# A change to a kernel

A Trainium2 kernel in raw Bass. Each change is traced through the code before it is run; then its result is given, and at the end why.

## The inputs

From the reference program:

~~~python
D_MODEL = 1024
BATCH = 1
SEQ = 512
DEPTH = 2
CHUNK = 64
HEAD_DIM = 64
ROPE_THETA = 10000.0
EPS = 1e-6
NEG = -1e30
SWA_WINDOW = 128
SWA_CHUNKS = SWA_WINDOW // CHUNK
SWA_Q_HEADS = 8
SWA_KV_HEADS = 2
SWA_GROUP = SWA_Q_HEADS // SWA_KV_HEADS
SWA_WIDTH = SWA_Q_HEADS * HEAD_DIM
SWA_KV_WIDTH = SWA_KV_HEADS * HEAD_DIM
SSM_WIDTH = 256
SSM_GROUP_CH = 16
SSM_GROUPS = SSM_WIDTH // SSM_GROUP_CH
SSM_STATE = 64
SSM_DT_MIN = 1e-3
SSM_DT_MAX = 1e-1
FOX_HEADS = 4
FOX_WIDTH = FOX_HEADS * HEAD_DIM
FOX_BLOCK = 128
MIX_WIDTH = SWA_WIDTH + SSM_WIDTH + FOX_WIDTH
D_FF = 2816
IN_SIZES = (SWA_WIDTH, SWA_KV_WIDTH, SWA_KV_WIDTH, SSM_WIDTH, FOX_WIDTH, FOX_WIDTH, FOX_WIDTH, FOX_HEADS)
IN_WIDTH = sum(IN_SIZES)
IN_SPLITS = tuple(int(s) for s in np.cumsum(IN_SIZES)[:-1])
MIX_SPLITS = (SWA_WIDTH, SWA_WIDTH + SSM_WIDTH)
kernel_name = "hymba_swa_s5_fox_macaron_trunk"
~~~

The reference program's inputs, by name, type and shape:

~~~text
x: float32 [1, 512, 1024]
norm_gains: float32 [2, 6, 1024]
ffn1_gate: float32 [2, 1024, 2816]
ffn1_up: float32 [2, 1024, 2816]
ffn1_down: float32 [2, 2816, 1024]
w_in: float32 [2, 1024, 1796]
swa_sinks: float32 [2, 8]
ssm_lambda_re: float32 [2, 16, 64]
ssm_lambda_im: float32 [2, 16, 64]
ssm_log_dt: float32 [2, 16]
ssm_b_re: float32 [2, 16, 64, 16]
ssm_b_im: float32 [2, 16, 64, 16]
ssm_c_re: float32 [2, 16, 16, 64]
ssm_c_im: float32 [2, 16, 16, 64]
ssm_d: float32 [2, 256]
ssm_glu_w: float32 [2, 256, 256]
ssm_glu_b: float32 [2, 256]
fox_f_bias: float32 [2, 4]
mix_norm_gain: float32 [2, 1024]
w_out: float32 [2, 1024, 1024]
ffn2_gate: float32 [2, 1024, 2816]
ffn2_up: float32 [2, 1024, 2816]
ffn2_down: float32 [2, 2816, 1024]
~~~

## The kernel

This version passes the check below. Parts that the changes do not touch are left out, as marked.

~~~python
from contextlib import ExitStack
import numpy as np
import concourse.bass as bass
from concourse import mybir
F32 = mybir.dt.float32
F32R = mybir.dt.float32r
BF16 = mybir.dt.bfloat16
I32 = mybir.dt.int32
ALU = mybir.AluOpType
ACT = mybir.ActivationFunctionType
AX = mybir.AxisListType
P = 128
SEQ = 512
# ... lines 14 to 17 left out
KD = D_MODEL // P
KF = D_FF // P
# ... lines 20 to 33 left out
NCH = SEQ // CL
# ... lines 35 to 43 left out
RAW_SLOTS, SPLIT_SLOTS = 4, 2
N_GU, N_DOWN, N_IN, N_OUT = 2 * KF, 2 * KD, 16, KD
U_GU1 = 0
U_DOWN1 = U_GU1 + N_GU
U_IN = U_DOWN1 + N_DOWN
U_OUT = U_IN + N_IN
U_GU2 = U_OUT + N_OUT
U_DOWN2 = U_GU2 + N_GU
U_LAYER = U_DOWN2 + N_DOWN
# ... lines 53 to 55 left out
X_SIG, X_QA, X_ROT = 2, 3, 4
assert all(u % RAW_SLOTS == 0 for u in (U_DOWN1, U_IN, U_OUT, U_GU2, U_DOWN2, U_LAYER))
# ... lines 58 to 61 left out
N_COLS = len(COLS)
N_AHEAD = TILE["vc0"]
IN_BANK0 = (0, 6, 8)
IN_BANK1 = (1, 7) + tuple(range(N_AHEAD, N_COLS))
CUM0 = 96
ITEMS = [("swa", j, None, i, list(range(max(0, i - 1), i + 1))) for j in range(SWA_PAIRS) for i in range(TOK)]
ITEMS += [("fox", h // 2, h, i, list(range(i + 1))) for h in range(FOX_HEADS) for i in range(TOK)]
N_ITEMS = len(ITEMS)
N_PAIRS = SWA_PAIRS + FOX_PAIRS
def units_of(m):
    return (m, 1) if m < TILE["fc"] else (m, 2) if m == TILE["fc"] else (m + 1, 1)
def bank_of(m):
    if m in IN_BANK0:
        return 0, IN_BANK0.index(m)
    if m in IN_BANK1:
        return 1, IN_BANK1.index(m)
    return {2: 2, 3: 3, 4: 5, 5: 6}[m], None
def gu_slot(u):
    return (0, X_SIG, 1, X_QA)[u] if u < 4 else u % 2
def in_slot(u):
    return (0, X_SIG, X_QA, X_QA, 1)[u] if u < 5 else (u + 1) % 2
# ... lines 83 to 89 stand in the diff
    pi = s % 3
    half = pi == 1 and i in (2, 3)
    slot = in_slot(i) if pi == 1 else gu_slot(i)
    since = ((2, 4, 3, 4, 5, 5, 2) if pi == 1 else (2, 4, 3, 4, 4, 3))[i]
    return (s // 3) * U_LAYER + STAGE_UNIT[pi] + i, slot, KD // 2 * (half and i == 3), KD // 2 if half and i == 2 else KD, since
def third(s):
    return (2, 3) if s % 3 == 1 else (2,)
def fourth(s):
    return 4 if s % 3 == 1 else 3
def last_item(pr):
    return (pr + 1) * TOK if pr < SWA_PAIRS else SWA_PAIRS * TOK + (pr - SWA_PAIRS + 1) * 2 * TOK
K_ID, K_CAUSAL, K_SWA, K_COS, K_SIN = 0, 128, 256, 512, 1024
K_ALL = 1536
R_GAIN, R_MIX, R_GLUB = 0, 96, 112
R_A = 116
# ... lines 105 to 121 left out
def build(nc, x, norm_gains, ffn1_gate, ffn1_up, ffn1_down, w_in, swa_sinks, lam_re, lam_im, log_dt,
# ... lines 123 to 129 left out
    with ExitStack() as ctx:
        def sb(name, shape, dt=F32):
            return ctx.enter_context(nc.sbuf_tensor(name, shape, dt))
        def sem(name):
            return ctx.enter_context(nc.semaphore(name))
        hT = sb("hT", [P, KD, SEQ])
        xl = sb("xl", [P, KD, SEQ], F32R)
        with ExitStack() as alias:
            yF = alias.enter_context(nc.sbuf_tensor("yF", [P, KD, SEQ], F32))
        xh = sb("xh", [P, KD, SEQ], F32R)
        raw = sb("raw", [P, RAW_SLOTS, KH, P])
        wh = sb("wh", [P, SPLIT_SLOTS, KH, P], F32R)
# ... lines 142 to 165 left out
        with ExitStack() as inside:
            Hh = inside.enter_context(nc.sbuf_tensor("Hh", [P, KF, SEQ], F32R))
            Hl = inside.enter_context(nc.sbuf_tensor("Hl", [P, KF, SEQ], F32R))
        with ExitStack() as setup:
            def at(name, shape):
                return setup.enter_context(nc.sbuf_tensor(name, shape, F32))
# ... lines 172 to 195 left out
        with ExitStack() as alias:
            yM = alias.enter_context(nc.sbuf_tensor("yM", [P, KD, SEQ], F32))
        kz = sb("kz", [P, 4, SEQ])
        with ExitStack() as alias:
            cmat = alias.enter_context(nc.sbuf_tensor("cmat", [P, 2, ST, P], F32))
# ... lines 201 to 207 left out
        yB = sb("yB", [P, 2, SEQ])
        sb("tmat_rest", [P, 2, SEQ])
        with ExitStack() as alias:
            whr = alias.enter_context(nc.sbuf_tensor("whr", [P, KD, P], F32R))
            wlr = alias.enter_context(nc.sbuf_tensor("wlr", [P, KD, P], F32R))
        rot = sb("rot", [P, 4, SEQ])
        gst = sb("gst", [P, 2, SEQ])
        hst = sb("hst", [P, 2, SEQ])
        u8 = sb("u8", [P, GROUPS, NCH])
        prob = sb("prob", [P, PROBS, SEQ])
        probT = sb("probT", [P, 2, SEQ])
        gluw = sb("gluw", [P, 2, 2 * P])
        branch_r = [hst[:, 0, :], hst[:, 1, :], gst[:, 0, :]]
        ps = [ctx.enter_context(nc.psum_tensor(f"ps{b}", [P, SEQ], F32)) for b in range(8)]
# ... lines 222 to 228 stand in the diff
        w_hi = sem("weight_hi_ready")
        w_split = sem("weight_split_ready")
        unit_done = sem("unit_multiplied")
        gu_free = sem("gate_up_banks_free")
        si_v = sem("silu_step_by_vector")
        si_a = sem("silu_step_by_scalar")
        h_full = sem("ffn_inside_ready")
        h_hi = sem("ffn_inside_hi_ready")
        h_lo = sem("ffn_inside_split_ready")
        sq_rdy = sem("square_of_output_ready")
        yv = sem("gained_output_ready")
        yn = sem("normed_output_ready")
        y_used = sem("output_bank_used")
        post_sum = sem("post_norm_sum_ready")
# ... lines 243 to 253 left out
        x_hi = sem("input_tile_hi_ready")
        x_rdy = sem("input_tile_split_ready")
# ... lines 256 to 289 left out
        proj_free = [sem(f"projection_bank{i}_free") for i in range(2)]
# ... lines 291 to 310 left out
        s_exp = sem("score_exp_ready")
# ... lines 312 to 322 left out
        br_r = sem("branch_rstd_ready")
# ... lines 324 to 329 left out
        def w_high(slot, k0, k1):
            return wh[:, slot, k0:k1, :] if slot < SPLIT_SLOTS else (whx, whq, whr)[slot - SPLIT_SLOTS][:, k0:k1, :]
        def w_low(slot, k0, k1):
            return wl[:, slot, k0:k1, :] if slot < SPLIT_SLOTS else (wlx, wlq, wlr)[slot - SPLIT_SLOTS][:, k0:k1, :]
        def w_tile(high, slot, k):
            return (w_high if high else w_low)(slot, k, k + 1).rearrange("p a n -> p (a n)")
        @block.sync
        def _(sp):
# ... lines 338 to 350 left out
            def load(n, slot, dst, src):
                sp.wait_ge(w_split, n + 1)
                sp.sem_inc(sp_gate, 1)
                sp.dma_start(dst, src).then_inc(landed[slot], 16)
            def columns(w, l, c0):
                return w[bass.ds(l, 1), :, c0].rearrange("a (k p) f -> p (a k) f", p=P)
            def ffn_loads(l, base_gu, base_down, gate, up, down):
                with sp.Fori(0, KF // 2) as j:
                    for i in range(4):
                        load(l * U_LAYER + j * 4 + base_gu + i, i, raw[:, i, 0:KD, :],
                             columns((gate, up)[i % 2], l, bass.ds(j * (2 * P) + (i // 2) * P, P)))
                with sp.Fori(0, KD // 2) as j:
                    for i in range(4):
                        rows = slice((i % 2) * KH * P, (i % 2 + 1) * KH * P)
                        load(l * U_LAYER + j * 4 + base_down + i, i, raw[:, i, :, :],
                             down[bass.ds(l, 1), rows, bass.ds(j * (2 * P) + (i // 2) * P, P)]
                             .rearrange("a (k p) f -> p (a k) f", p=P))
            def mixer_params(l):
                sp.wait_ge(y_used, l * (3 * KD) + KD + 2)
                sp.dma_start(view2(cosr[:, :, :]), const[:, K_COS:K_ALL]).then_inc(m_load, 16)
                sp.dma_start(gluw[:, :, :], glu_w[bass.ds(l, 1)].rearrange("a (k p) n -> p (a k) n", p=P)).then_inc(m_load, 16)
            for l in range(DEPTH):
                ffn_loads(l, U_GU1, U_DOWN1, ffn1_gate, ffn1_up, ffn1_down)
                for m, (_, c0) in enumerate(COLS):
# ... lines 375 to 378 left out
                    for h in range(nu):
                        u = u0 + h
                        load(l * U_LAYER + U_IN + u, u % 4, raw[:, u % 4, 0:nk, :],
                             w_in[bass.ds(l, 1), h * nk * P:(h + 1) * nk * P, c0:c0 + P]
                             .rearrange("a (k p) f -> p (a k) f", p=P))
                with sp.Fori(0, N_OUT // 4) as j:
                    for i in range(4):
                        load(l * U_LAYER + j * 4 + U_OUT + i, i, raw[:, i, 0:KD, :],
# ... lines 387 to 394 left out
        def _(pe):
            pe.sem_inc(unit_done, SPLIT_SLOTS)
            pe.wait_ge(s_in, 16 * 8)
            pe.wait_ge(s_in2, 16)
            for k in range(KD):
                if k == 7:
                    pe.wait_ge(h_new, 1)
                for t in range(TOK):
                    mm = pe.transpose(ps[1 + k % 7][:, t * P:(t + 1) * P],
                                      yF[:, 2 * t + k // 4, (k % 4) * P:(k % 4 + 1) * P], ident[:, :])
                mm.then_inc(s_xt, 1)
                if k == 0:
                    pe.wait_ge(s_set, 1)
                    pe.transpose(ps[0][:, 0:R_A], sig[0:R_A, 0, 0:P], ident[0:R_A, 0:R_A]).then_inc(s_set2, 1)
                    pe.transpose(ps[0][:, P:P + R_B], sig[0:R_B, 1, 0:P], ident[0:R_B, 0:R_B]).then_inc(s_set2, 1)
            def three(bank, slot, kw, kx, first, last):
                pe.matmul(bank, w_tile(True, slot, kw), xh[:, kx, :], start=first, stop=False)
                pe.matmul(bank, w_tile(True, slot, kw), xl[:, kx, :], start=False, stop=False)
                return pe.matmul(bank, w_tile(False, slot, kw), xh[:, kx, :], start=False, stop=last)
            def unit_x(n, slot, bank, k0=0, nk=KD):
                pe.wait_ge(w_split, n + RAW_SLOTS + 1)
# ... lines 416 to 436 stand in the diff
                    if step == len(FIRST) - 2:
                        pre_norm(s)
                    for u in us_:
                        if u not in seen:
                            seen.add(u)
                            pe.wait_ge(w_split, cols[u][0] + RAW_SLOTS + 1)
                    for k in ks:
                        pe.wait_ge(x_hi, xn * KD + k + 1)
                        for u in us_:
                            bank = ps[u][:, :]
                            pe.matmul(bank, w_tile(True, cols[u][1], k), xh[:, k, :], start=(k == 0), stop=False)
                            pe.matmul(bank, w_tile(False, cols[u][1], k), xh[:, k, :], start=False, stop=False)
                        pe.wait_ge(x_rdy, xn * KD + k + 1)
                        for u in us_:
                            mm = pe.matmul(ps[u][:, :], w_tile(True, cols[u][1], k), xl[:, k, :], start=False, stop=(k == KD - 1))
                            if k == KD - 1:
                                mm.then_inc(unit_done, cols[u][2])
# ... lines 454 to 456 left out
            def post_norm(dn):
                pe.wait_ge(y_used, dn + KD + 1)
# ... lines 459 to 461 left out
            def ssm_matrix(l, step):
                if step >= 2:
                    pe.wait_ge(z_ev, l * STEPS + step - 1)
                bank = ps[SET_BANK[step % 2]]
                if step == 0:
                    pe.wait_ge(z_bc, (l + 1) * (16 * 9))
                    for ri in range(2):
                        for T in range(2):
                            mm = pe.transpose(bank[:, (ri * 2 + T) * P:(ri * 2 + T + 1) * P], cnat[:, ri, T, :], ident[:, :])
                elif step <= 4:
                    pe.wait_ge(z_vd, l * 12 + 6)
                    ri, th = (step - 1) // 2, (step - 1) % 2
                    for t in range(4):
                        mm = pe.transpose(bank[:, t * P:(t + 1) * P],
                                          bbd[:, ri, th * 4 + t, :, :].rearrange("p i c -> p (i c)"), ident[:, :])
                else:
                    pe.wait_ge(z_ev, l * STEPS + step)
                    for t in range(ST):
                        for ri in range(2):
                            for h in range(2):
                                r = slice(64 * h, 64 * h + 64)
                                mm = pe.matmul(ps[SET_BANK[h]][:, t * 16:t * 16 + 16],
                                               bbd[r, ri, t, :, :].rearrange("p i c -> p (i c)"),
                                               cT[r, ri, t, :], start=(ri == 0), stop=(ri == 1), skip_group_check=True)
                                if t == ST - 1 and ri == 1 and h == 0:
                                    mm.then_inc(g_mm, 1)
                mm.then_inc(z_mm, 1)
            def ffn(l, base_gu, base_down, f_ffn, d_base):
                pi = 2 * f_ffn
                tiles = l * (2 * KF) + f_ffn * KF
                n0 = l * U_LAYER + base_gu
                pe.wait_ge(gu_free, tiles + 2)
                first_four([(n0 + i, gu_slot(i), 1) for i in range(4)], l * 4 + STAGE_X[pi], l * 3 + pi)
                for u in range(4, 8):
                    if u == 6:
                        pe.wait_ge(pre_r, l * 3 + pi + 1)
                    unit_x(n0 + u, gu_slot(u), ps[2 * gu_pair(u // 2) + u % 2][:, :])
                def four(j, step_of, first=False):
                    for i in range(4):
                        if i % 2 == 0:
                            pe.wait_ge(gu_free, tiles + 3 + i // 2 if first else j * 2 + (tiles + i // 2 + 1))
                        unit_x(j * 4 + (n0 + i), gu_slot(4 + i), ps[2 * (i // 2) + i % 2][:, :])
# ... lines 504 to 515 left out
                def down_pair(j, peeled):
                    for i in range(4):
                        n = j * 4 + (l * U_LAYER + base_down + i)
                        if i % 2 == 0:
                            pe.wait_ge(y_used, j * 2 + (l * (3 * KD) + d_base + i // 2 + 1))
                        pe.wait_ge(w_split, n + RAW_SLOTS + 1)
                        if peeled and i < 2:
                            pe.wait_ge(h_lo, l * (2 * KF) + f_ffn * KF + (i + 1) * KH)
                        bank = ps[DOWN[i // 2]][:, :]
                        slot = down_slot(i)
                        for k in range(KH):
                            f = (i % 2) * KH + k
                            pe.matmul(bank, wh[:, slot, k, :], Hh[:, f, :], start=(f == 0), stop=False)
                            pe.matmul(bank, wh[:, slot, k, :], Hl[:, f, :], start=False, stop=False)
                            mm = pe.matmul(bank, wl[:, slot, k, :], Hh[:, f, :], start=False, stop=(f == KF - 1))
                        mm.then_inc(unit_done, 1)
# ... lines 532 to 535 left out
            def mixer(l):
                base = l * U_LAYER + U_IN
                def bank_free(m):
                    b, place = bank_of(m)
                    if place is not None:
                        pe.wait_ge(proj_free[b], l * len((IN_BANK0, IN_BANK1)[b]) + place + 1)
                def project(m):
# ... lines 543 to 545 left out
                    for h in range(nu):
                        unit_x(base + u0 + h, in_slot(u0 + h), ps[b][:, :], h * (KD // nu), KD // nu)
                def project_half(m, half):
                    b, place = bank_of(m)
                    u = units_of(m)[0]
                    if half == 0:
                        bank_free(m)
                        pe.wait_ge(w_split, base + u + RAW_SLOTS + 1)
                    for k in range(half * (KD // 2), (half + 1) * (KD // 2)):
                        mm = three(ps[b][:, :], in_slot(u), k, k, k == 0, k == KD - 1)
                    if half:
                        mm.then_inc(unit_done, 1)
                def values(v):
                    pe.wait_ge(vt_rdy, l * 3 + v + 1)
                    if v:
                        pe.wait_ge(pt_rdy, l * N_ITEMS + VALUES_AT[v] - LAG_T + 1)
                    for t in range(TOK):
                        mm = pe.transpose(ps[PT_BANK][:, t * P:(t + 1) * P], vT[:, t * P:(t + 1) * P], ident[:, :])
                    mm.then_inc(vt_mm, 1)
                def ssm_in():
# ... lines 566 to 568 left out
                    for t in range(ST):
                        for h in range(2):
                            for ri in range(2):
                                mm = pe.matmul(ps[BU_BANK[ri]][64 * h:64 * h + 64, t * NCH:(t + 1) * NCH],
                                               vmat[:, ri, t, 64 * h:64 * h + 64], u8[:, 2 * t + h, :],
                                               start=True, stop=True, skip_group_check=True)
                    mm.then_inc(bu_mm, 1)
# ... lines 576 to 585 left out
                def ssm_out():
                    pe.wait_ge(hs_rdy, l + 1)
                    for t in range(ST):
                        for ri in range(2):
                            for h in range(2):
                                r = slice(64 * h, 64 * h + 64)
                                mm = pe.matmul(ps[Y_BANK[h]][:, t * NCH + 1:(t + 1) * NCH], cmat[r, ri, t, :],
                                               hst[r, ri, t * NCH:(t + 1) * NCH - 1],
                                               start=False, stop=(ri == 1), skip_group_check=True)
                                if t == ST - 1 and ri == 1:
                                    mm.then_inc(sy_mm if h else o_mm, 1)
                def scores(n):
                    kind, j, h, i, keys = ITEMS[n]
                    g = l * N_ITEMS + n
                    if n >= 2:
                        pe.wait_ge(s_exp, g - 1)
                    bank = ps[S_BANK[n % 2]]
                    k0, nk = keys[0] * P, len(keys) * P
                    if kind == "swa":
                        if i == 0:
                            pe.wait_ge(qk_rdy, l * (1 + SWA_PAIRS) + 2 + j)
                        for a in range(2):
                            o = bank[:, a * 2 * P:a * 2 * P + nk]
                            pe.matmul(o, qa[:, j, i * P:(i + 1) * P], kz[:, 2 * (j // 2) + a, k0:k0 + nk],
                                      start=True, stop=False, skip_group_check=True)
                            mm = pe.matmul(o, identb[:, :], maskb[:, 3 * P - nk:3 * P],
                                           start=False, stop=True, skip_group_check=True)
                    else:
# ... lines 614 to 616 left out
                        pe.matmul(bank[:, 0:nk], qf[0:HD + 2, h, i * P:(i + 1) * P], kf[0:HD + 2, h, k0:k0 + nk],
                                  start=True, stop=False, skip_group_check=True)
                        mm = pe.matmul(bank[:, nk - P:nk], identb[:, :], maskb[:, 0:P],
                                       start=False, stop=True, skip_group_check=True)
                    mm.then_inc(s_mm, 1)
                def turn(n):
                    kind, j, h, i, keys = ITEMS[n]
                    g = l * N_ITEMS + n
# ... lines 625 to 631 left out
                    for a in range(2 if kind == "swa" else 1):
                        for b in range(len(keys)):
                            mm = pe.transpose(ps[PT_BANK][:, c * P:(c + 1) * P],
                                              prob[:, n % PROBS, a * 2 * P + b * P:a * 2 * P + (b + 1) * P], ident[:, :])
                            c += 1
                    mm.then_inc(pt_mm, 1)
                def attend(n):
                    kind, j, h, i, keys = ITEMS[n]
                    g = l * N_ITEMS + n
                    pe.wait_ge(pt_rdy, g + 1)
                    pr = j if kind == "swa" else SWA_PAIRS + j
                    if n == 0:
                        pe.wait_ge(proj_free[0], (l + 1) * len(IN_BANK0) + 1)
# ... lines 645 to 647 left out
                    for a in (range(2) if kind == "swa" else [h % 2]):
                        for b, kt in enumerate(keys):
# ... lines 650 to 653 left out
                            mm = pe.matmul(ps[PV_BANK][64 * a:64 * a + 64, i * P:(i + 1) * P], v,
# ... lines 655 to 657 left out
                    mm.then_inc(pv_mm, 1)
                def branch_sum(b):
                    pe.wait_ge(b_add, l * 4 + (3, 4)[b])
                    if b == 0:
                        pe.wait_ge(bu_free, l + 1)
                    else:
                        pe.wait_ge(gl_lg, l * 2 + 1)
                    pe.matmul(ps[BRANCH[b][0]][:, :], ones[:, :], acc[:, :], start=True, stop=True).then_inc(b_mm, 1)
                def fox_sum(d):
                    pe.wait_ge(b_sq, l * KD + d + 1)
                    pe.matmul(ps[BRANCH[2][0]][:, :], ones[:, :], sq[:, d % 2, :], start=(d == 6), stop=(d == 7)).then_inc(b_mm, 1)
                def glu():
                    pe.wait_ge(y_ld, (l + 1) * 16)
                    for m in range(2):
                        for k in range(2):
# ... lines 673 to 678 stand in the diff
                           l * 4 + STAGE_X[1], l * 3 + 1)
                for m in range(4, N_AHEAD):
                    project(m)
                    if m == SSM_IN_AHEAD:
                        ssm_in()
                    if m == TILE["va"] + 2:
                        values(0)
                for s in range(N_ITEMS + LAG_PV):
                    if s == SSM_OUT_AT - 2:
                        ssm_direct()
                    if s == SSM_OUT_AT:
                        ssm_out()
                    if s < N_ITEMS:
                        scores(s)
                    if s in PROJECT_AT:
                        project_half(PROJECT_AT[s], 0)
                    if s - 1 in PROJECT_AT:
                        project_half(PROJECT_AT[s - 1], 1)
                    if LAG_T <= s < N_ITEMS + LAG_T:
                        turn(s - LAG_T)
                    if s >= LAG_PV:
                        attend(s - LAG_PV)
                    if s in VALUES_AT:
# ... lines 702 to 723 stand in the diff
                mixer(l)
                ffn(l, U_GU2, U_DOWN2, 1, 2 * KD)
            for half in range(2):
                pe.wait_ge(h_new, KD + DEPTH * 3 * KD - (4 if half == 0 else 0))
                for t in range(TOK):
                    for k in range(4):
                        mm = pe.transpose(ps[2 * t + half][:, k * P:(k + 1) * P],
                                          hT[:, 4 * half + k, t * P:(t + 1) * P], ident[:, :])
                    mm.then_inc(s_row, 1)
        @block.scalar
        def _(act):
            for k in range(KD):
                act.wait_ge(s_xt, k + 1)
                act.activation(hT[:, k, :], ps[1 + k % 7][:, :], ACT.Copy).then_inc(h_new, 1)
            act.activation(maskb[:, :], full[:, 0, 0:K_COS - K_CAUSAL], ACT.Copy).then_inc(act_c, 1)
# ... lines 739 to 749 left out
            def split(n, q, slot4, slot, nk, occupant=2, k0=0):
                act.wait_ge(landed[slot4], q * 16 + 16)
                act.wait_ge(unit_done, n + SPLIT_SLOTS + 1 - occupant)
                act.activation(w_high(slot, k0, nk), raw[:, slot4, 0:nk - k0, :], ACT.Copy).then_inc(w_hi, 1)
            def split_unit(n, slot, nk=KD, occupant=2, k0=0):
                split(n, n // 4, n % 4, slot, nk, occupant, k0)
            def split_ahead(s, i):
                n, slot, k0, k1, since = ahead(s, i)
                split_unit(n, slot, k1, since, k0)
# ... lines 759 to 770 left out
            def pre_norm(s):
                l, pi = s // 3, s % 3
                for d in range(KD):
                    act.wait_ge(h_new, s * KD + d + 1)
                    act.activation(xh[:, d, :], hT[:, d, :], ACT.Copy,
                                   scale=prm[:, bass.ds(l * 48 + STAGE_GAIN[pi] * KD + d, 1)]).then_inc(x_hi, 1)
# ... lines 777 to 784 left out
            def square_out(dn, last_unit, bank):
                act.wait_ge(unit_done, last_unit + SPLIT_SLOTS + 1)
                act.wait_ge(y_used, dn + 1)
                act.activation(sq[:, bank % 2, :], ps[bank][:, :], ACT.Square).then_inc(sq_rdy, 1)
            def ssm_matrix(l, step):
                act.wait_ge(z_mm, l * STEPS + step + 1)
                bank = ps[SET_BANK[step % 2]]
                if step == 0:
                    for ri in range(2):
                        for h in range(2):
                            r = slice(64 * h, 64 * h + 64)
                            src = bank[r, ri * 2 * P:(ri + 1) * 2 * P].rearrange("p (t g c) -> p t g c", g=2, c=16)
                            last = act.activation(cT[r, ri, :, :], src[:, :, h, :], ACT.Copy, scale=-1.0 if ri else 1.0)
                            last.then_inc(z_ev if ri and h else act_c, 1)
                elif step <= 4:
# ... lines 800 to 803 left out
                    act.activation(evict[:, step % 2, :], bank[:, :], ACT.Copy).then_inc(z_ev, 1)
# ... lines 805 to 810 left out
            def ffn(l, base_gu, base_down, f_ffn, d_base):
# ... lines 812 to 825 left out
                n0 = l * U_LAYER + base_gu
                for f in range(4):
                    if f >= 2:
                        split_unit(n0 + 6 + f, gu_slot(6 + f))
                    sigmoid(tiles + f)
                    if f < 2:
                        split_unit(n0 + 6 + f, gu_slot(6 + f))
                    if f == 0:
                        act.wait_ge(unit_done, n0 + 3 + SPLIT_SLOTS + 1)
                    high(tiles + f, f % 2, bass.ds(f, 1))
                def four(j, step_of, i0=0, free=None):
                    for i in range(i0, 4):
# ... lines 838 to 856 left out
                def down_pair(j, peeled):
                    for i in range(4):
                        n = j * 4 + (l * U_LAYER + base_down + i)
                        split(n, j + (l * U_LAYER + base_down) // 4, i, down_slot(i), KH)
# ... lines 861 to 863 left out
                        if i % 2 == 1 and not (peeled and i == 1):
                            square_out(j * 2 + (l * (3 * KD) + d_base + i // 2 - 1), n - 2, DOWN[1 - i // 2])
# ... lines 866 to 872 left out
                square_out(l * (3 * KD) + d_base + KD - 1, l * U_LAYER + base_down + N_DOWN - 1, DOWN[1])
            def mixer(l):
                base = l * U_LAYER + U_IN
                def swap(m, r):
                    act.wait_ge(unit_done, base + units_of(m)[0] + SPLIT_SLOTS + 1)
# ... lines 878 to 896 left out
                for u in range(5, N_AHEAD + 3):
                    if u > 6:
                        split_unit(base + u, in_slot(u))
# ... lines 900 to 907 left out
                def exps(n):
                    kind, j, h, i, keys = ITEMS[n]
                    act.wait_ge(s_max, l * N_ITEMS + n + 1)
                    nk = len(keys) * P
                    b = n % PROBS
                    if kind == "swa":
# ... lines 914 to 918 left out
                        for a in range(2):
                            act.activation(stat[:, b, 4 + a:5 + a],
                                           sinks[:, bass.ds(l, 1), 2 * j + a:2 * j + a + 1].rearrange("p a h -> p (a h)"),
                                           ACT.Exp, bias=stat[:, b, a:a + 1]).then_inc(s_exp if a else act_c, 1)
                    else:
                        act.activation(prob[:, b, 0:nk], ps[S_BANK[n % 2]][:, 0:nk], ACT.Exp,
                                       bias=stat[:, b, 0:1], accum_out=stat[:, b, 2:3]).then_inc(s_exp, 1)
                def turned(n):
                    kind, j, h, i, keys = ITEMS[n]
                    g = l * N_ITEMS + n
# ... lines 929 to 933 left out
                def pair_out(pr):
                    act.wait_ge(pv_mm, l * N_ITEMS + last_item(pr))
# ... lines 936 to 956 left out
                def branch_root(b):
                    bank, _, _, width = BRANCH[b]
# ... lines 959 to 962 left out
                    root(ps[bank][:, :], width, branch_r[b], br_ln, l * 3 + b + 1, br_r)
                def x_high(d):
                    act.wait_ge(x_full, l * KD + d + 1)
                    act.activation(xh[:, d, :], full[:, d % 2, :], ACT.Copy).then_inc(x_hi, 1)
                for s in range(N_ITEMS + LAG_PV):
                    if LAG_T <= s < N_ITEMS + LAG_T:
                        turned(s - LAG_T)
                    if s < N_ITEMS:
# ... lines 971 to 976 left out
                    if s - 2 in PROJECT_AT and PROJECT_AT[s - 2] + 2 < N_COLS:
                        u = units_of(PROJECT_AT[s - 2] + 2)[0]
                        split_unit(base + u, in_slot(u))
# ... lines 980 to 985 left out
                                           ACT.Copy).then_inc(y0_rdy, 1)
                    if s in SQUARE_AT:
                        square(SQUARE_AT[s])
                    if s - 1 in GELU_AT:
                        T = GELU_AT.index(s - 1)
                        act.wait_ge(gl_v, l * 6 + 2 * T + 1)
                        sigmoid_of(sig[:, 1, :], 2.0 * GELU_C, l * 12 + 3 * T)
                    if s in (20, 21):
                        m = s - 20
                        act.wait_ge(gl_lg, l * 2 + m + 1)
                        sigmoid_of(gst[:, m, :], 1.0, l * 12 + 6 + 3 * m)
                    if s == 22:
                        branch_root(0)
                    if s == 27:
# ... lines 1000 to 1026 stand in the diff
            for l in range(DEPTH):
                pre_norm(l * 3)
                ffn(l, U_GU1, U_DOWN1, 0, 0)
                post_norm(l * 3)
                pre_norm(l * 3 + 1)
                mixer(l)
                post_norm(l * 3 + 1)
                pre_norm(l * 3 + 2)
                ffn(l, U_GU2, U_DOWN2, 1, 2 * KD)
                post_norm(l * 3 + 2)
            for half in range(2):
                for t in range(TOK):
                    act.wait_ge(s_row, half * TOK + t + 1)
                    if half == 0 and t == 0:
                        act.wait_ge(h_new, KD + DEPTH * 3 * KD)
                    act.activation(yF[:, 2 * t + half, :], ps[2 * t + half][:, :], ACT.Copy).then_inc(s_rowc, 1)
        @block.vector
        def _(dve):
# ... lines 1045 to 1050 left out
            dve.sem_inc(w_split, RAW_SLOTS)
            dve.sem_inc(gu_free, 2)
            dve.sem_inc(y_used, 2)
            dve.sem_inc(proj_free[0], 1)
            dve.sem_inc(proj_free[1], 1)
# ... lines 1056 to 1110 left out
            def low(n, slot4, slot, nk, k0=0):
                dve.wait_ge(w_hi, n + 1)
                V.tensor_tensor(w_low(slot, k0, nk), raw[:, slot4, 0:nk - k0, :],
                                w_high(slot, k0, nk).bitcast(F32), ALU.subtract).then_inc(w_split, 1)
            def low_unit(n, slot, nk=KD, k0=0):
                low(n, n % 4, slot, nk, k0)
            def low_ahead(s, i):
                n, slot, k0, k1, _ = ahead(s, i)
                low_unit(n, slot, k1, k0)
            def x_low(s, d):
                l, pi = s // 3, s % 3
                dve.wait_ge(x_hi, (l * 4 + STAGE_X[pi]) * KD + d + 1)
                V.scalar_tensor_tensor(xl[:, d, :], hT[:, d, :], prm[:, bass.ds(l * 48 + STAGE_GAIN[pi] * KD + d, 1)],
                                       xh[:, d, :].bitcast(F32), ALU.mult, ALU.subtract).then_inc(x_rdy, 1)
# ... lines 1125 to 1132 left out
            def out_last(l, dn, y, d, half, bank, which):
                dve.wait_ge(sq_rdy, dn + 1)
                V.tensor_scalar(y, ps[bank][:, :], prm[:, bass.ds(l * 48 + which * KD + d, 1)], half,
                                ALU.mult, ALU.mult).then_inc(yv, 1)
                dve.wait_ge(yv, dn + 1)
                dve.sem_inc(y_used, 1)
            def out_tile(l, dn, y, d, half, bank, which, first):
                dve.wait_ge(sq_rdy, dn + 1)
                V.tensor_scalar(y, ps[bank][:, :], prm[:, bass.ds(l * 48 + which * KD + d, 1)], half,
                                ALU.mult, ALU.mult).then_inc(yv, 1)
                if first:
                    V.tensor_copy(acc[:, :], sq[:, bank % 2, :]).then_inc(y_used, 1)
                else:
                    dve.wait_ge(y_used, dn + 2)
                    V.tensor_tensor(acc[:, :], acc[:, :], sq[:, bank % 2, :], ALU.add).then_inc(y_used, 1)
# ... lines 1148 to 1163 left out
            def ffn(l, base_gu, base_down, f_ffn, d_base, post_gain):
# ... lines 1165 to 1174 left out
                def times_up(fn, fb, b, n_up):
                    dve.wait_ge(unit_done, n_up + SPLIT_SLOTS + 1)
# ... lines 1177 to 1185 left out
                n0 = l * U_LAYER + base_gu
# ... lines 1187 to 1189 left out
                dve.wait_ge(unit_done, n0 + 1 + SPLIT_SLOTS + 1)
                dve.wait_ge(pre_r, s + 1)
                for f in range(4):
                    fn = tiles + f
                    dve.wait_ge(unit_done, n0 + 2 * f + SPLIT_SLOTS + 1)
                    if f >= 2:
                        low_unit(n0 + 6 + f, gu_slot(6 + f))
                    silu(fn, gu_pair(f), (lambda: low_h(fn - 1, (f - 1) % 2, bass.ds(f - 1, 1))) if f else (lambda: low_ahead(s, 5)))
                    if f < 2:
                        low_unit(n0 + 6 + f, gu_slot(6 + f))
                    times_up(fn, f % 2, gu_pair(f), n0 + 2 * f + 1)
                def powers_step(k):
# ... lines 1202 to 1211 left out
                    step = (lambda: V.tensor_tensor(a, c_i, p_i, ALU.mult), lambda: V.tensor_tensor(b, c_i, p_r, ALU.mult),
# ... lines 1213 to 1216 left out
                def four(j, i0=0, set_up=False):
                    for i in range(i0, 4):
# ... lines 1219 to 1223 left out
                        if i % 2 == 0:
                            dve.wait_ge(unit_done, n - 2 + SPLIT_SLOTS + 1)
# ... lines 1226 to 1238 left out
                def down_pair(j, peeled):
                    for i in range(4):
                        n = j * 4 + (l * U_LAYER + base_down + i)
                        low(n, i, down_slot(i), KH)
                        if peeled and i == 0:
                            dve.wait_ge(unit_done, l * U_LAYER + base_gu + N_GU - 2 + SPLIT_SLOTS + 1)
                            silu(fn, gu_pair(KF - 1), lambda: low_h(fn - 1, 0, bass.ds(KF - 2, 1)))
                            times_up(fn, 1, gu_pair(KF - 1), l * U_LAYER + base_gu + N_GU - 1)
                            low_h(fn, 1, bass.ds(KF - 1, 1))
                        if i % 2 == 1 and not (peeled and i == 1):
                            d = j * 2 + (i // 2 - 1)
                            out_tile(l, d + (l * (3 * KD) + d_base),
                                     yF[:, bass.ds(d, 1), :].rearrange("p a n -> p (a n)"), d, 0.5,
                                     DOWN[1 - i // 2], post_gain, peeled)
# ... lines 1253 to 1259 left out
                out_last(l, l * (3 * KD) + d_base + KD - 1, yF[:, KD - 1, :], KD - 1, 0.5, DOWN[1], post_gain)
            def mixer(l):
                base = l * U_LAYER + U_IN
                mlink = link
                def complete(m):
                    u0, nu = units_of(m)
                    dve.wait_ge(unit_done, base + u0 + nu - 1 + SPLIT_SLOTS + 1)
                def free(m, done=None, count=0):
                    if bank_of(m)[1] is not None:
                        if done is not None:
                            dve.wait_ge(done, count)
                        dve.sem_inc(proj_free[bank_of(m)[0]], 1)
# ... lines 1272 to 1337 left out
                def maxes(n):
# ... lines 1339 to 1341 left out
                    dve.wait_ge(s_mm, l * N_ITEMS + n + 1)
# ... lines 1343 to 1352 left out
                def norms(n):
# ... lines 1354 to 1356 left out
                    dve.wait_ge(s_exp, l * N_ITEMS + n + 1)
# ... lines 1358 to 1369 left out
                def x_tile(d):
                    b = 0 if d < 4 else 1 if d < 6 else 2
                    src = qa[:, d, :] if d < 4 else yB[:, d - 4, :] if d < 6 else qf[:, 2 * (d - 6), :]
                    dve.wait_ge(br_r, l * 3 + b + 1)
                    if d >= 2:
                        dve.wait_ge(x_rdy, (l * 4 + 2) * KD + d - 1)
                    V.scalar_tensor_tensor(full[:, d % 2, :], src, prm[:, bass.ds(R_MIX + l * 8 + d, 1)],
                                           branch_r[b], ALU.mult, ALU.mult).then_inc(x_full, 1)
                def x_tile_low(d):
                    dve.wait_ge(x_hi, (l * 4 + 2) * KD + d + 1)
                    V.tensor_tensor(xl[:, d, :], full[:, d % 2, :], xh[:, d, :].bitcast(F32),
                                    ALU.subtract).then_inc(x_rdy, 1)
# ... lines 1382 to 1391 left out
                for u in range(5, N_AHEAD + 3):
                    if u > 6:
                        low_unit(base + u, in_slot(u))
# ... lines 1395 to 1414 left out
                for s_ in range(N_ITEMS + LAG_N):
                    if s_ < N_ITEMS:
                        maxes(s_)
                    if s_ >= LAG_N:
                        norms(s_ - LAG_N)
                    if s_ - 2 in PROJECT_AT:
                        m = PROJECT_AT[s_ - 2]
# ... lines 1422 to 1425 left out
                        if m + 2 < N_COLS:
                            u = units_of(m + 2)[0]
                            low_unit(base + u, in_slot(u))
                    if s_ in GELU_AT:
                        T = GELU_AT.index(s_)
# ... lines 1431 to 1436 left out
                    if s_ - 2 in GELU_AT:
                        T = GELU_AT.index(s_ - 2)
# ... lines 1439 to 1441 left out
                    if s_ == 20:
# ... lines 1443 to 1447 left out
                    if s_ in (21, 22):
                        m = s_ - 21
                        dve.wait_ge(gl_a, l * 12 + 9 + 3 * m)
                        V.tensor_tensor(yB[:, m, :].rearrange("p (c j) -> p j c", j=CL),
                                        us[:, m, :].rearrange("p (j c) -> p j c", j=CL),
                                        gst[:, m, :].rearrange("p (j c) -> p j c", j=CL), ALU.mult).then_inc(gl_v, 1)
                    if s_ in ADD_AT:
                        d = ADD_AT[s_]
                        dve.wait_ge(b_sq, l * KD + d + 1)
                        if d in (1, 5):
                            if d == 5:
                                dve.wait_ge(b_mm, l * 4 + 1)
                            V.tensor_tensor(acc[:, :], sq[:, 0, :], sq[:, 1, :], ALU.add).then_inc(b_add, 1)
                        else:
                            dve.wait_ge(b_add, l * 4 + d - 1)
                            V.tensor_tensor(acc[:, :], acc[:, :], sq[:, d % 2, :], ALU.add).then_inc(b_add, 1)
                    if s_ in XLO_AT:
# ... lines 1465 to 1490 stand in the diff
                x_low(0, d)
            for l in range(DEPTH):
                ffn(l, U_GU1, U_DOWN1, 0, 0, 1)
                post_norm(l * 3, lambda d: yF[:, d, :])
                mixer(l)
                post_norm(l * 3 + 1, lambda d: yM[:, d, :])
                ffn(l, U_GU2, U_DOWN2, 1, 2 * KD, 5)
                post_norm(l * 3 + 2, lambda d: yF[:, d, :])
        @block.gpsimd
        def _(pool):
            G = nc.gpsimd
            def await_(semaphore, value):
                pool.wait_ge(semaphore, value)
                pool.sem_inc(pool_gate, 1)
# ... lines 1505 to 1536 left out
            def ssm_setup(l):
                lt = slice(l * ST, (l + 1) * ST)
                if l:
                    await_(unit_done, l * U_LAYER + SPLIT_SLOTS)
# ... lines 1541 to 1607 left out
            for l in range(DEPTH):
                ssm_setup(l)
                await_(y_used, l * (3 * KD) + KD + 2)
# ... lines 1611 to 1632 left out
                settle(G.tensor_tensor(hst[:, 1, :], hst[:, 1, :], im_c, ALU.add))
                pool.sem_inc(hs_rdy, 1)
                await_(o_mm, l + 1)
                await_(sy_mm, l + 1)
                G.memset(kf[HD:HD + 2, :, :], 1.0)
                settle(G.memset(qf[HD:HD + 2, :, :], 1.0))
                await_(cum_rdy, l + 1)
                for h in range(FOX_HEADS):
                    r = P - FOX_HEADS + h
                    pool.dma_start(qf[HD:HD + 1, h, :], full[r:r + 1, 0, :]).then_inc(aug_ld, 16)
                    pool.dma_start(kf[HD + 1:HD + 2, h, :], full[r:r + 1, 1, :]).then_inc(aug_ld, 16)
                await_(gl_v, l * 6 + 4)
                by_chunk = mix_y[l].rearrange("m (g h) (j c) -> h (m g) j c", g=8, j=CL)
                for j in range(CL):
                    pool.dma_start(by_chunk[:, :, j, :], u8[16 * j:16 * j + 16, :, :]).then_inc(y_st, 16)
# ... lines 1648 to 1653 stand in the diff
GELU_AT = (6, 9)
PROJECT_AT = {0: 9, 4: 10, 8: 11, 12: 12, 16: 13, 19: 14}
VALUES_AT = (None, 8, 20)
SSM_IN_AHEAD, TURN_AHEAD, SSM_OUT_AT = 7, 10, 4
XHI_AT = {23: 0, 24: 1, 25: 2, 26: 3, 28: 4, 29: 5}
XLO_AT = {24: 0, 25: 1, 26: 2, 27: 3, 29: 4, 30: 5}
_INS = ["x", "norm_gains", "ffn1_gate", "ffn1_up", "ffn1_down", "w_in", "swa_sinks", "ssm_lambda_re",
        "ssm_lambda_im", "ssm_log_dt", "ssm_b_re", "ssm_b_im", "ssm_c_re", "ssm_c_im", "ssm_d", "ssm_glu_w",
        "ssm_glu_b", "fox_f_bias", "mix_norm_gain", "w_out", "ffn2_gate", "ffn2_up", "ffn2_down"]
def kernel(**inputs):
    import concourse.bacc as bacc
    from concourse.bass_utils import run_bass_kernel_spmd
    nc = bacc.Bacc("TRN2", target_bir_lowering=False, num_devices=1)
    arrays, args = {}, []
    for name in _INS:
# ... lines 1669 to 1677 left out
~~~

## The check

Each version is built for the chip and then run in the instruction-level simulator with its race detector on. The run must end, and the outputs must be finite and agree with the reference within bounds. A version can fail by a data race, a semaphore race, a deadlock, NaN or inf, wrong values, a read of memory that it has not written, or a refusal by the build. The simulator fills memory that was never written with NaN and refuses most reads of bytes that still belong to an earlier tile.

## Change 1, to the kernel above

~~~diff
--- before.py
+++ after.py
@@ -83,7 +83,9 @@
 def down_slot(i):
     return i % 2
 def out_slot(i):
-    return (1, 0, X_ROT)[i] if i < 3 else i % 2
+    return (1, 0, X_ROT, X_QA)[i] if i < 4 else i % 2
+def out_bank(d):
+    return (6, 1, 2, 3, 4, 5, 2, 3)[d]
 def gu_pair(f):
     return f if f < 4 else f % 2
 def ahead(s, i):
@@ -222,7 +224,7 @@
         S_BANK, PT_BANK, PV_BANK, Y_BANK = (2, 3), 4, 0, (5, 7)
         SET_BANK = (4, 5)
         BU_BANK, POST_BANK, PRE_BANK = (6, 7), 6, 7
-        DOWN, OUT = (4, 5), (2, 3)
+        DOWN = (4, 5)
         GLU_BANK = (5, 7)
         BRANCH = ((6, 0, 3, 4 * P), (5, 4, 5, 2 * P), (7, 6, 7, 2 * P))
         landed = [sem(f"weight_landed{i}") for i in range(RAW_SLOTS)]
@@ -416,21 +418,6 @@
                 for k in range(nk):
                     mm = three(bank, slot, k, k0 + k, k0 + k == 0, k0 + k == KD - 1)
                 mm.then_inc(unit_done, 1)
-            def first_two(n, banks, xn, ks, slots):
-                for k in ks:
-                    pe.wait_ge(x_hi, xn * KD + k + 1)
-                    if k == 0:
-                        pe.wait_ge(w_split, n + 1 + RAW_SLOTS + 1)
-                    for i in range(2):
-                        bank = ps[banks[i]][:, :]
-                        pe.matmul(bank, w_tile(True, slots[i], k), xh[:, k, :], start=(k == 0), stop=False)
-                        pe.matmul(bank, w_tile(False, slots[i], k), xh[:, k, :], start=False, stop=False)
-                    pe.wait_ge(x_rdy, xn * KD + k + 1)
-                    for i in range(2):
-                        mm = pe.matmul(ps[banks[i]][:, :], w_tile(True, slots[i], k), xl[:, k, :], start=False,
-                                       stop=(k == KD - 1))
-                        if k == KD - 1:
-                            mm.then_inc(unit_done, 1)
             def first_four(cols, xn, s):
                 seen = set()
                 for step, (ks, us_) in enumerate(FIRST):
@@ -673,6 +660,21 @@
                             mm = pe.matmul(ps[GLU_BANK[m]][:, :], gluw[:, k, m * P:(m + 1) * P], us[:, k, :],
                                            start=(k == 0), stop=(k == 1))
                         mm.then_inc(gl_mm, 1)
+                def out_part(d0, ks):
+                    n = l * U_LAYER + U_OUT + d0
+                    for k in ks:
+                        if k == 0:
+                            pe.wait_ge(w_split, n + 1 + RAW_SLOTS + 1)
+                            if d0 == 0:
+                                pe.wait_ge(proj_free[1], (l + 1) * len(IN_BANK1) + 1)
+                                pe.wait_ge(br_r, l * 3 + 1)
+                            else:
+                                pe.wait_ge(s_exp, (l + 1) * N_ITEMS)
+                        pe.wait_ge(x_rdy, (l * 4 + 2) * KD + k + 1)
+                        for d in (d0, d0 + 1):
+                            mm = three(ps[out_bank(d)][:, :], out_slot(d), k, k, k == 0, k == KD - 1)
+                            if k == KD - 1:
+                                mm.then_inc(unit_done, 1)
                 for m in range(2):
                     bank_free(m)
                 first_four([(base, in_slot(0), 1), (base + 1, in_slot(1), 1), (base + 3, in_slot(2), 2), (base + 4, in_slot(4), 1)],
@@ -702,22 +704,21 @@
                         values(VALUES_AT.index(s))
                     if s in SUM_AT:
                         branch_sum(SUM_AT[s])
+                    if s in OUT_AT:
+                        out_part(0, OUT_AT[s])
                     if s == 29:
                         fox_sum(6)
                     if s == 19:
                         glu()
-                n = l * U_LAYER + U_OUT
-                pe.wait_ge(y_used, l * (3 * KD) + KD + 2)
-                slots = [out_slot(i) for i in range(2)]
-                first_two(n, OUT, l * 4 + 2, range(0, 3), slots)
+                out_part(2, range(0, 3))
                 fox_sum(7)
-                first_two(n, OUT, l * 4 + 2, range(3, KD), slots)
-                def out_four(j, i0, slot):
-                    for i in range(i0, 4):
-                        pe.wait_ge(y_used, l * (3 * KD) + KD + j * 4 + i + 1)
-                        unit_x(l * U_LAYER + j * 4 + U_OUT + i, slot(i), ps[OUT[i % 2]][:, :])
-                out_four(0, 2, out_slot)
-                out_four(1, 0, lambda i: out_slot(4 + i))
+                out_part(2, range(3, 6))
+                out_part(0, range(6, KD))
+                out_part(2, range(6, KD))
+                for d in range(4, KD):
+                    if d >= 6:
+                        pe.wait_ge(y_used, l * (3 * KD) + KD + d - 1)
+                    unit_x(l * U_LAYER + U_OUT + d, out_slot(d), ps[out_bank(d)][:, :])
                 post_norm(l * (3 * KD) + KD)
             for l in range(DEPTH):
                 ffn(l, U_GU1, U_DOWN1, 0, 0)
@@ -1000,27 +1001,21 @@
                         branch_root(1)
                     if s in XHI_AT:
                         x_high(XHI_AT[s])
-                    if s == 30:
-                        for i in range(3):
-                            split_unit(l * U_LAYER + U_OUT + i, out_slot(i), KD, 4 if i == 2 else 2)
+                    if s in OUT_SPLIT_AT:
+                        i = OUT_SPLIT_AT[s]
+                        split_unit(l * U_LAYER + U_OUT + i, out_slot(i), KD, (2, 2, 4, 5)[i])
                 square(7)
                 branch_root(2)
                 x_high(6)
                 x_high(7)
-                def out_four(j, i0):
-                    for i in range(i0, 4):
-                        n = l * U_LAYER + j * 4 + U_OUT + i
-                        if j or i != 2:
-                            split_unit(n, out_slot(4 * j + i), KD, 3 if j == 0 else 2)
-                        square_out(l * (3 * KD) + KD + j * 4 + i - 2, n - 2, OUT[i % 2])
-                out_four(0, 2)
-                for j in range(1, N_OUT // 4):
-                    out_four(j, 0)
-                for i in (2, 3):
-                    if i == 3:
+                n = l * U_LAYER + U_OUT
+                for d in range(KD):
+                    for i in SPLIT_BEHIND.get(d, ()):
+                        split_unit(n + i, out_slot(i), KD, {4: 3, 5: 5}.get(i, 2))
+                    if d == 7:
                         split_ahead(l * 3 + 2, 0)
                         split_ahead(l * 3 + 2, 1)
-                    square_out(l * (3 * KD) + KD + 4 + i, l * U_LAYER + U_OUT + 4 + i, OUT[i % 2])
+                    square_out(l * (3 * KD) + KD + d, n + d, out_bank(d))
             act.wait_ge(prm_rdy, 1)
             for i in range(4):
                 split_ahead(0, i)
@@ -1465,26 +1460,20 @@
                         x_tile_low(XLO_AT[s_])
                     if s_ in XHI_AT:
                         x_tile(XHI_AT[s_])
-                    if s_ == 31:
-                        for i in range(3):
-                            low_unit(l * U_LAYER + U_OUT + i, out_slot(i))
+                    if s_ - 1 in OUT_SPLIT_AT:
+                        i = OUT_SPLIT_AT[s_ - 1]
+                        low_unit(l * U_LAYER + U_OUT + i, out_slot(i))
                 x_tile(6)
                 x_tile(7)
                 x_tile_low(6)
                 x_tile_low(7)
-                def out_four(j, i0):
-                    for i in range(i0, 4):
-                        if j or i != 2:
-                            low_unit(l * U_LAYER + j * 4 + U_OUT + i, out_slot(4 * j + i))
-                        d = j * 4 + i - 2
-                        out_tile(l, l * (3 * KD) + KD + d, yM[:, d, :], d, 1.0, OUT[i % 2], 3, d == 0)
-                out_four(0, 2)
-                for j in range(1, N_OUT // 4):
-                    out_four(j, 0)
-                out_tile(l, l * (3 * KD) + KD + 6, yM[:, 6, :], 6, 1.0, OUT[0], 3, False)
+                for d in range(KD - 1):
+                    for i in SPLIT_BEHIND.get(d, ()):
+                        low_unit(l * U_LAYER + U_OUT + i, out_slot(i))
+                    out_tile(l, l * (3 * KD) + KD + d, yM[:, d, :], d, 1.0, out_bank(d), 3, d == 0)
                 low_ahead(l * 3 + 2, 0)
                 low_ahead(l * 3 + 2, 1)
-                out_last(l, l * (3 * KD) + KD + 7, yM[:, 7, :], 7, 1.0, OUT[1], 3)
+                out_last(l, l * (3 * KD) + KD + 7, yM[:, 7, :], 7, 1.0, out_bank(7), 3)
             for i in range(4):
                 low_ahead(0, i)
             for d in range(KD):
@@ -1648,6 +1637,9 @@
                 await_(y_st, (l + 1) * (16 * CL))
                 pool.dma_start(us[:, :, :], mix_y[l].rearrange("m p n -> p m n")).then_inc(y_ld, 16)
 EXP_LN_SET = 6
+SPLIT_BEHIND = {0: (4, 5), 4: (6,), 5: (7,)}
+OUT_SPLIT_AT = {21: 0, 22: 1, 30: 2, 31: 3}
+OUT_AT = {26: (0,), 27: (1,), 28: (2,), 29: (3,), 31: (4,), 32: (5,)}
 SQUARE_AT = {12: 0, 13: 1, 16: 2, 20: 3, 22: 4, 23: 5, 28: 6}
 SUM_AT = {21: 0, 24: 1}
 ADD_AT = {14: 1, 17: 2, 21: 3, 24: 5}
~~~

### Trace

1. Hunks in order.
- `out_slot`: unit 3 moves to X_QA. `out_bank` gives PSUM banks 6,1,2,3,4,5,2,3, and `OUT` goes.
- PE: `first_two` goes. `out_part(d0, ks)` accumulates two columns over chosen k, with waits on `w_split`, `proj_free[1]`, `br_r`, `s_exp` and `x_rdy`.
- PE item loop: `out_part(0, OUT_AT[s])` is added. The tail is reordered, and the old first `y_used` wait goes.
- Scalar: splits of units 0..3 move to steps 21, 22, 30, 31; a tail loop over d replaces `out_four`.
- Vector: lows run one step later, with a matching tail loop.
- Tables: SPLIT_BEHIND, OUT_SPLIT_AT, OUT_AT.

2. `unit_done` order. Does PE still finish units in number order? Columns 0 and 1 increment in `out_part(0, range(6, KD))`, columns 2 and 3 in the following `out_part(2, range(6, KD))`, then 4..7 by `unit_x`. The last input unit ends at s=20 (`PROJECT_AT` 19:14), before s=26. The Trainium skill's TensorE page says matmuls start and complete in program order, so the counts keep their meaning. k coverage is 0..5 by OUT_AT plus 6,7 for d0=0; 0..2, 3..5, 6..7 for d0=2. Each k appears once, with start at 0 and stop at 7.

3. Split order on Scalar. Input units are split up to s=14 (`PROJECT_AT[12]`=12, m+2=14), so 21, 22, 30, 31 and then 4,5,6,7 keep unit order, as `w_hi` counts require. Vector lows at 22, 23, 31, 32 and then 4..7 agree.

4. Weight slots. `split` waits for `unit_done >= n + 3 - occupant`; with the initial 2, this means unit n-occupant is finished.
- Out unit 0: slot 1, occupant 2, input unit 14, `in_slot(14)` = 15%2 = 1.
- Out unit 1: slot 0, input unit 15, `in_slot(15)` = 0.
- Unit 2: occupant 4 reaches input unit 14; X_ROT overlays `rot`, as before and at the same step 30.
- Unit 4: slot 0, occupant 3, unit 1, which is in slot 0.
- Unit 5: slot 1, occupant 5, unit 0, which is in slot 1.
- Units 6 and 7: occupant 2, units 4 and 5, same slots.
- FFN2 ahead: `gu_slot(0)`=0 waits for out unit 6; unit 2 in slot 1, since 3, waits for unit 7; unit 3 in X_QA, since 4, waits for unit 7, hence also unit 3.
All agree.

5. X_QA for unit 3: is something in `qa` still read at Scalar step 31? The slot's allocation is left out; its name and size (whq plus wlq 8 KiB) point to `qa`. Its late readers are `x_tile(d)` with `src = qa[:, d, :] if d < 4`, at vector steps 23..26. Scalar ran `x_high(3)` at step 26, which waits `x_full >= l * KD + 4`, incremented by `x_tile(3)`. So those reads are complete. SWA scores (items 0..15) precede `exps(15)` through `s_max`. The vector write of wlq waits on `w_hi`, which follows the same chain. Fox outputs lie in `qf`. The suspicion ends at `act.wait_ge(x_full, l * KD + d + 1)`.

6. Bank 6 (column 0), open from s=26. The latest earlier users are BU_BANK and `branch_sum(0)` at s=21; the last reader is `branch_root(0)` at Scalar step 22. `pe.wait_ge(br_r, l * 3 + 1)` orders it. After column 0, `post_norm` uses POST_BANK 6 once `y_used >= dn + KD + 1`, which is seven out tiles, so tile 0 was read by both engines.

7. Bank 1 (column 1). Its users are the IN_BANK1 projections. `proj_free[1]` starts at 1 and gains len(IN_BANK1) per layer, so `(l + 1) * len(IN_BANK1) + 1` means every one was freed. The last free belongs to project 14, ended at PE step 20, and vector treats it at 21. The next use of bank 1 is FFN2's `first_four`, which first waits on `x_hi`, itself behind `h_new` and the post norm's sum and root.

8. Banks 2 and 3 (columns 2, 3): the score banks. `s_exp >= (l + 1) * N_ITEMS` is one increment per item (swa increments only at a=1), so every exp has read them, and maxes came before each exp. Reuse by d=6 waits `y_used >= base + 5`; minus the initial 2, tiles 0..2 are done, including bank 2. d=7 waits base + 6, so tile 3 in bank 3 is done.

9. Banks 4 and 5 (columns 4, 5) have no own wait. Bank 4 is PT_BANK: `attend(31)` waited `pt_rdy`, earlier in PE's queue. Bank 5 is BRANCH[1], read by `branch_root(1)`; x_rdy for k=4 needs `x_tile(4)`, which waits `br_r >= l*3+2`. PE passed that x_rdy in `out_part(0, (4,))`. Bank 7's fox sum stays apart from the open groups, so the zero region of a `first_mm` (one bank, by the PSUM page) touches none of them.

10. Could the waits inside the item loop cycle? PE step 26 needs x_rdy k=0: vector step 24, Scalar step 23, vector `x_tile(0)` at 23, `branch_root(0)` at Scalar 22, PE 21. All precede. k=1,2,3 at 27,28,29 need vector 25,26,27. k=4 at 31 needs vector 29; k=5 at 32 needs vector 30; `branch_root(1)` at Scalar 27 needs PE 24. `w_split` for unit 1 needs vector 23, Scalar 22, unit 15 done at PE 20. No cycle.

11. Do steps 32 exist? PE runs to N_ITEMS + LAG_PV and N_ITEMS is 32, so OUT_AT 32 needs LAG_PV of at least 1. Vector step 32, which lows unit 3, needs LAG_N of at least 1. Both constants stand in left-out lines; the names mean positive lags. Nothing printed contradicts it.

12. Tail of the tile loop. After the item loop `out_part(2, 0..2)` needs lows 2, 3 and then `fox_sum(7)` feeds `branch_root(2)`, x tiles 6 and 7, and columns 0, 1. `fox_sum(7)` waits for `square(7)`, which Scalar reaches without an out unit. Scalar d=0 waits units 1 and 0; vector d=0 lows 4, 5 and takes tile 0. d=4 splits unit 6 after unit 4 is done; d=5 splits 7 after unit 5. The `y_used` wait of PE unit 6 is for tiles 0..2 only. Raw slots: the load of unit n needs low n-4, so 6 and 7 need lows 2 and 3. No cycle.

13. `sq` parity: `bank % 2` over 6,1,2,3,4,5,2,3 is 0,1,0,1,0,1,0,1, the old alternation. The first overwrite follows `fox_sum(6)` and `fox_sum(7)`, since unit 0 ends after both on PE.

14. yM overlays kz and the regions after it. Its first write still follows unit 0, which still needs all eight x tiles, so the removed order is preserved. The removed first `y_used` wait only counted FFN1 tiles, already behind the mixer's own inputs.

15. Weighing. No fault was found on the printed lines. What remains is unseen: LAG_N and LAG_PV, the whq placement, and any left-out use of `OUT`. The riskiest new access is the early write of unit 3 into X_QA, closed by the `x_full` wait of `x_high(3)`; next is bank 6, closed by `br_r`. The forecast is a run that ends with right values.

Verdict before the run: it passes the check (chance of passing: 82 in 100).

### Result

The version passed the check. It also gave the right result on a Trainium2 chip.

## Why change 1 passed

A near version failed with a data race:

~~~text
RaceCondition: Single-core race (core 0)
WRITE(wh) without proper synchronization with prior op READ(wh) which is DVE instruction #556, but this WRITE is only synchronized with DVE instructions through #555.
Prior Instruction I-10687 : DVE TensorTensor wait:S[weight_hi_ready]>=84 out=[dt.float32r@wl_set:[[2816, 128], [1, 1024]]] in=[dt.float32@raw_set+4224:[[5632, 128], [1, 1024]], dt.float32@wh_set:[[2816, 128], [1, 1024]]] op=AluOpType.subtract  update:S[weight_split_ready]++1
[cut]
~~~

From that version to this one:

~~~diff
--- before.py
+++ after.py
@@ -84,5 +84,5 @@
     return i % 2
 def out_slot(i):
-    return (1, 0, X_ROT, X_QA)[i] if i < 4 else (i + 1) % 2
+    return (1, 0, X_ROT, X_QA)[i] if i < 4 else i % 2
 def out_bank(d):
     return (6, 1, 2, 3, 4, 5, 2, 3)[d]
@@ -1012,5 +1012,5 @@
                 for d in range(KD):
                     for i in SPLIT_BEHIND.get(d, ()):
-                        split_unit(n + i, out_slot(i), KD, 4 if i < 6 else 2)
+                        split_unit(n + i, out_slot(i), KD, {4: 3, 5: 5}.get(i, 2))
                     if d == 7:
                         split_ahead(l * 3 + 2, 0)
~~~

The place most easily broken is the hand-over of `wh` slot 0 from the output projection to FFN2. `split_ahead(l * 3 + 2, 0)` writes slot 0 (`gu_slot(0)`), with `since` 2. In layer 0 that is unit 84, which waits `unit_done >= 85`, so unit 82, output column 6, is finished. The write is safe only if no unit after column 6 used slot 0. The line `else i % 2` makes it so: column 6 takes slot 0 and column 7 slot 1.

In the near version `(i + 1) % 2` put column 7 in slot 0. The message names that reader: `weight_hi_ready>=84` is unit 83, which is 76 + 7; `raw_set+4224` is raw slot 3; `wl_set` without offset is slot 0. This is the low subtraction of column 7. The writer is not named; units are split in number order, so the next write of slot 0 after unit 83 is this `split_ahead` of unit 84. PE's reads of column 7's weights stood equally unordered.

With the parity turned, columns 4 and 5 change slots too, so their occupants become column 1 (`4: 3`) and column 0 (`5: 5`). The deciding rule, from the code: the unit waited for must be the last user of the part of the slot that is overwritten, or a later unit, unless another wait already covers that user.

The trace in hindsight. The forecast was right. Step 4 decided it: it paired output units 0, 1 and 4 to 7, and FFN2's units 0, 2 and 3, with the slot's last user or a later unit, including "`gu_slot(0)`=0 waits for out unit 6", the pairing whose loss is the near version's race. Step 11 rested on the unprinted `LAG_PV` and `LAG_N`, and step 5 guessed that X_QA's buffers overlay `qa`. The pass settles in the simulator that the steps 32 run, since without vector's step 32 `w_split` would stall and without PE's step 32 columns 0 and 1 would lack k = 5 and come out wrong, and that the early write of unit 3 is ordered. The chip run gave the right result; that alone does not prove each ordering.

To carry over. When a change renumbers the slots of a stage's last weight units, check the next stage's prefetch as well: the unit its fixed `since` distance waits for must be the last user of the part of the slot it overwrites, or a later unit, unless another wait already covers that user.
